# A change to a kernel

A Trainium2 kernel in raw Bass. Each change is traced through the code before it is run; then its result is given, and at the end why.

## The inputs

From the reference program:

~~~python
D_MODEL = 2048
BATCH = 1
SEQ = 256
DEPTH = 1
HEAD_DIM = 128
N_HEADS = D_MODEL // HEAD_DIM
MIX_W = N_HEADS * HEAD_DIM
A_HEADS = 3 * N_HEADS // 8
C_HEADS = N_HEADS // 4
B_HEADS = N_HEADS - A_HEADS - C_HEADS
A_W = A_HEADS * HEAD_DIM
B_W = B_HEADS * HEAD_DIM
C_W = C_HEADS * HEAD_DIM
DIL_PATTERNS = ((128, 1), (512, 4), (2048, 16))
BAND_BLK = 128
NSA_KV = 2
NSA_GROUP = B_HEADS // NSA_KV
KV_W = NSA_KV * HEAD_DIM
CMP_LEN = 32
CMP_STRIDE = 16
SLC_LEN = 64
SLC_TOPN = 8
NSA_WINDOW = 512
FORCE = 1e4
MOBA_BLK = 256
MOBA_TOPK = 3
GATHER_QBLK = 16
REL_BUCKETS = 32
REL_MAX_DIST = 1024
PEER_HEADS = 8
PEER_NKEYS = 128
PEER_EXPERTS = PEER_NKEYS * PEER_NKEYS
PEER_DQ = 256
PEER_TOPK = 16
PEER_TOKBLK = 128
PLE_DIM = 256
EPS = 1e-6
PROJ_SPLITS = (A_W, A_W, A_W, B_W, KV_W, KV_W, KV_W, KV_W, KV_W, KV_W, 3 * B_HEADS, C_W, C_W, C_W)
PROJ_COLS = sum(PROJ_SPLITS)
PROJ_BOUNDS = tuple(int(c) for c in np.cumsum(PROJ_SPLITS)[:-1])
_drawn_inputs = setup_inputs
def setup_inputs(seed: int = 0) -> dict:
    key = jax.random.key(seed)
    k = jax.random.split(key, 20)
    f32 = jnp.float32
    def nrm(kk, shape, scale):
        return jax.random.normal(kk, shape, f32) * scale
    return {
        'x': nrm(k[0], (BATCH, SEQ, D_MODEL), 1.0),
        'p': nrm(k[1], (DEPTH, BATCH, SEQ, PLE_DIM), 1.0),
        'ln_mix': 1.0 + nrm(k[2], (DEPTH, D_MODEL), 0.02),
        'w_in': nrm(k[3], (DEPTH, D_MODEL, PROJ_COLS), D_MODEL ** -0.5),
        'cmp_wk': nrm(k[4], (DEPTH, CMP_LEN, HEAD_DIM, HEAD_DIM), (CMP_LEN * HEAD_DIM) ** -0.5),
        'cmp_wv': nrm(k[5], (DEPTH, CMP_LEN, HEAD_DIM, HEAD_DIM), (CMP_LEN * HEAD_DIM) ** -0.5),
        'cmp_pos': nrm(k[6], (DEPTH, CMP_LEN, HEAD_DIM), 0.1),
        'out_norm': 1.0 + nrm(k[7], (DEPTH, MIX_W), 0.02),
        'w_out': nrm(k[8], (DEPTH, MIX_W, D_MODEL), MIX_W ** -0.5),
        'rel_bias': nrm(k[9], (REL_BUCKETS, N_HEADS), 0.5),
        'ln_ffn': 1.0 + nrm(k[10], (DEPTH, D_MODEL), 0.02),
        'peer_wq': nrm(k[11], (DEPTH, D_MODEL, PEER_HEADS * PEER_DQ), D_MODEL ** -0.5),
        'peer_keys': nrm(k[12], (DEPTH, PEER_HEADS, 2, PEER_NKEYS, PEER_DQ // 2), (PEER_DQ // 2) ** -0.5),
        'peer_u': nrm(k[13], (DEPTH, PEER_EXPERTS, D_MODEL), D_MODEL ** -0.5),
        'peer_v': nrm(k[14], (DEPTH, PEER_EXPERTS, D_MODEL), PEER_HEADS ** -0.5),
        'ln_ple': 1.0 + nrm(k[15], (DEPTH, D_MODEL), 0.02),
        'ple_gate': nrm(k[16], (DEPTH, D_MODEL, D_MODEL), D_MODEL ** -0.5),
        'ple_proj': nrm(k[17], (DEPTH, PLE_DIM, D_MODEL), PLE_DIM ** -0.5),
        'ln_final': 1.0 + nrm(k[18], (D_MODEL,), 0.02),
    }
def setup_inputs(seed=0):
    import zlib
    import numpy as np
    out = dict(_drawn_inputs(seed))
    spreads = {}
    factors = {'out_norm': 2.83, 'ln_ffn': 8.617, 'ln_ple': 64.0, 'ln_final': 8.126}
    for name, (base, spread) in spreads.items():
        noise = np.random.default_rng([zlib.crc32(name.encode()), seed]).standard_normal(out[name].shape)
        drawn = base * np.exp(spread * noise) if base else spread * noise
        out[name] = __import__('jax').numpy.asarray(drawn.astype(out[name].dtype))
    for name, factor in factors.items():
        out[name] = (out[name] * factor).astype(out[name].dtype)
    return out
~~~

## The kernel

This version passes the check below. Parts that the changes do not touch are left out, as marked.

~~~python
import math
import numpy as np
import concourse.bass as bass
from concourse import mybir
SEQ, D, HD = 256, 2048, 128
P = 128
TT = SEQ // P
KT = D // P
A_H, B_H, C_H, KV = 6, 6, 4, 2
NH = A_H + B_H + C_H
GROUP = B_H // KV
GATES = 3 * B_H
# ... lines 13 to 15 left out
PEER_H, NKEYS, TOPK = 8, 128, 16
PLE = 256
BUCKETS, MAX_DIST = 32, 1024
# ... lines 19 to 31 left out
IN_ORDER = [KC // 2, VC // 2, *range(QB // 2, KC // 2), KS // 2, VS // 2, KW // 2, VW // 2,
            *[(u + 2 * n) // 2 for n in range(A_H // 2) for u in (QA, KA, VA)],
            QC // 2, KCC // 2, QC // 2 + 1, KCC // 2 + 1, VCC // 2, VCC // 2 + 1]
AT_GROUP = {g: n for n, g in enumerate(IN_ORDER)}
Q_UNIT = [*range(QA, QA + A_H), *range(QB, QB + B_H), *range(QC, QC + C_H)]
SQ_UNIT = [*range(KA, KA + A_H), *range(KS, KS + B_H), *range(KCC, KCC + C_H)]
CHUNK_K, CHUNK_C = 8, 256
# ... lines 39 to 44 stand in the diff
VBLK = 3
VGATH = 672
VDENSE = D - VGATH
# ... lines 48 to 52 left out
RLEN = 384
def bias_table():
    dist = 255 - np.arange(RLEN)
# ... lines 56 to 60 left out
    out = np.zeros((BUCKETS + 2, NH + RLEN), np.float32)
    out[BUCKETS, :A_H] = 1.0
    out[BUCKETS + 1, A_H:NH] = 1.0
    out[bucket, NH + np.arange(RLEN)] = 1.0
    count = (dist <= 128).astype(int) + (dist % 4 == 0) + (dist % 16 == 0)
    dilated = np.where((dist >= 0) & (count > 0), np.log(np.maximum(count, 1)), NEG)
    out[BUCKETS, NH:] = dilated
# ... lines 68 to 83 left out
        self.eng, self.sem, self.n, self.base = eng, sem, 0, 0
# ... lines 85 to 93 left out
        self.before, self.per_turn = self.n, per_turn
# ... lines 95 to 98 left out
def build(nc, x, p, ln_mix, w_in, cmp_wk, cmp_wv, cmp_pos, out_norm, w_out, rel_bias, ln_ffn,
# ... lines 100 to 104 left out
    def at(name, offset, shape, dt=fp32):
        return nc.alloc_sbuf_tensor_at(name, shape, dt, offset=base + offset)
# ... lines 107 to 113 left out
    KB = 1024
    hres = at("hres", 0, [P, TT, D])
    xn = at("xn", 16 * KB, [P, TT, D])
# ... lines 117 to 120 left out
    gain = at("gain", 32 * KB, [P, D])
    bias = at("bias", 16 * KB, [P, NH, RLEN])
    raw = [at(f"raw{r}", (40 + 8 * r) * KB, [P, CHUNK_K, CHUNK_C]) for r in range(RING)]
    whi = [at(f"whi{b}", (72 + 8 * b) * KB, [P, CHUNK_K, CHUNK_C], f32r) for b in range(2)]
    wlo = [at(f"wlo{b}", (88 + 8 * b) * KB, [P, CHUNK_K, CHUNK_C], f32r) for b in range(2)]
# ... lines 126 to 129 left out
    sc = [at(f"sc{b}", o_att + b * 1536, [P, RLEN]) for b in range(2)]
    pb = [at(f"pb{b}", o_att + 3072 + b * 1536, [P, RLEN]) for b in range(3)]
    gatest = at("gatest", o_att + 3072, [GATES, SEQ])
    pts = [at(f"pts{b}", o_att + 7680 + b * 1536, [P, RLEN]) for b in range(2)]
# ... lines 134 to 139 stand in the diff
    keyst = at("keyst", 190 * KB, [P, 2 * PEER_H, NKEYS])
    scores = at("scores", 168 * KB, [P, TT * PEER_H, 2, NKEYS])
    keys = at("keys", 176 * KB, [P, 2 * PEER_H, HD])
    pproj = [at(f"pproj{k}", (160, 32)[k] * KB, [P, D]) for k in range(PLE // P)]
    pp_keep = at("pp_keep", 16 * KB, [P, TT, D])
    pp_made = at("pp_made", 56 * KB, [P, TT, D])
    ptile = at("ptile", 40 * KB, [P, TT, PLE])
# ... lines 147 to 153 stand in the diff
    hot1 = [[at(f"hot1_{t}_{b}", o_spread[t] + 2 * b * KB, [P, TOKB, NKEYS]) for b in range(HOTS[t])]
            for t in range(TT)]
# ... lines 156 to 165 left out
    pp = at("pp", 136 * KB, [P, TT, D])
    squares = at("squares", 160 * KB, [P, TT, D])
    sig = [at(f"sig{b}", (152 + 2 * b) * KB, [P, TT * CHUNK_C]) for b in range(2)]
    place, cursor = placer(172 * KB)
    wg = place("wg", [P, KT, GATES])
    wghi = place("wghi", [P, KT, GATES], f32r)
    wglo = place("wglo", [P, KT, GATES], f32r)
    tabl = place("tabl", [BUCKETS + 2, NH + RLEN])
    rvec = at("rvec", 152 * KB, [NH, RLEN])
# ... lines 175 to 230 left out
    bank = [banks[:, b, :] for b in range(8)]
# ... lines 232 to 237 left out
    ppdram = nc.dram_tensor("p_projected", (P, TT, D), fp32, kind="Internal").ap()
    def sem(name):
        return nc.alloc_semaphore(name)
# ... lines 241 to 256 left out
    stages = ["in", "out", "wq", "gate"]
    landed = [sem(f"weights_landed{r}") for r in range(RING)]
    hi_ready = {s: sem(f"{s}_whi") for s in stages if s != "wq"}
    lo_ready = {s: sem(f"{s}_wlo") for s in stages if s != "wq"}
# ... lines 261 to 272 stand in the diff
    sq_added = sem("squares_added")
# ... lines 274 to 280 left out
    fetched = [sem(f"rows_fetched{r}") for r in range(GRING)]
    eaten = sem("rows_used")
# ... lines 283 to 292 left out
    U_FETCHES = PEER_H * TT * TOPK // GRING
# ... lines 294 to 301 left out
    CALLS = calls()
# ... lines 303 to 330 left out
    WIDE_BANKS = {"out": [(0, 1), (4, 5)], "gate": [(0, 1), (3, 4)]}
# ... lines 332 to 344 left out
    with block:
        @block.sync
        def _(sp):
            sp.dma_start(gmix[:, :], gmix_in).then_inc(gain_in, 16)
            for c in range(XP):
                n, h = divmod(c, 2)
                col = IN_ORDER[n // 2] * CHUNK_C
                sp.dma_start(raw[n][:, h * XK:(h + 1) * XK, :], w_in[0, c * XK * P:(c + 1) * XK * P, col:col + CHUNK_C]
                             .rearrange("(k q) c -> q k c", q=P)).then_inc(landed[n] if h else half_in[n], 16)
                sp.dma_start(xraw[:, c * XK:(c + 1) * XK, :], xt[:, c * XK:(c + 1) * XK, :]).then_inc(xt_in[c], 16)
            def stream(stage, ngroups, after=None, between=None):
# ... lines 356 to 358 left out
                def turn(i, peeled, narrow=False):
                    for r in range(RING):
                        if not peeled:
                            sp.wait_ge(lo_ready[stage], i * RING + r - RING + 1)
                        elif after:
                            sp.wait_ge(lo_ready[after], 2 * NG[after] - RING + r + 1)
# ... lines 365 to 367 left out
                        if narrow:
                            sp.dma_start(raw[r][:, :, :], view[:, r % 2, :, bass.ds(col, CHUNK_C)])\
                                .then_inc(landed[r], 16)
                        else:
                            sp.dma_start(wide(raw[r]), wide_view[:, r, :, bass.ds(2 * i * CHUNK_C, 2 * CHUNK_C)])\
                                .then_inc(landed[r], 16)
                turn(0, True)
# ... lines 375 to 380 left out
                for i in range(1, ngroups // 2):
                    turn(i, False, narrow=i >= WIDE_TURNS)
            for n in range(IN_CHUNKS):
# ... lines 384 to 386 left out
                col = g * CHUNK_C + (GATES if g >= QC // 2 else 0)
                rows_ = slice(half * CHUNK_K * P, (half + 1) * CHUNK_K * P)
                if n >= 2:
                    sp.dma_start(raw[r][:, :, :], w_in[0, rows_, col:col + CHUNK_C].rearrange("(k q) c -> q k c", q=P))\
                        .then_inc(landed[r], 16)
                if n == 1:
                    sp.dma_start(wg[:, :, :], w_in[0, :, GATE_COL:GATE_COL + GATES].rearrange("(k q) c -> q k c", q=P))\
                        .then_inc(wg_in, 16)
                if n in CMP_LOAD_AT:
# ... lines 396 to 402 stand in the diff
                sp.wait_ge(s_pv, NC_)
                for tt in range(TT):
                    sp.dma_start(hres[:, tt, :], x[0, tt * P:(tt + 1) * P, :]).then_inc(x_in, 16)
            stream("out", NG["out"], after="in", between=x_once_more)
# ... lines 407 to 413 left out
            for j in range(WQ_PER * NG["wq"]):
# ... lines 415 to 423 stand in the diff
            sp.wait_ge(norm_done["ffn"], 1 + 4 * TT)
            sp.wait_ge(mm_done["wq"], WQ_PER * NG["wq"])
# ... lines 426 to 432 left out
            for c in range(VBODY):
# ... lines 434 to 436 left out
                if c == VRING - 1:
                    sp.wait_ge(pp_sb, 8 + TT)
                    sp.wait_ge(eaten, PEER_STEPS * TOPK)
# ... lines 440 to 445 left out
            stream("gate", NG["gate"])
# ... lines 447 to 454 left out
        def _(pool):
# ... lines 456 to 465 left out
            pool.dma_start(tabl[:, NH:], table[:, NH:]).then_inc(small_in, 16)
            pool.dma_start(tabl[BUCKETS:, 0:NH], table[BUCKETS:, 0:NH]).then_inc(small_in, 16)
            pool.dma_start(tabl[0:BUCKETS, 0:NH], rel_bias).then_inc(small_in, 16)
            pool.dma_start(posn[:, :], cmp_pos[0]).then_inc(small_in, 16)
            pool.dma_start(ongn[:, :], out_norm[0].rearrange("(h d) -> h d", d=HD)).then_inc(small_in, 16)
            for n, g in enumerate((ln_ffn, ln_ple)):
                pool.dma_start(gainn[n * KT:(n + 1) * KT, :], g[0].rearrange("(k q) -> k q", q=P)).then_inc(small_in, 16)
            def split_first_lo(stage):
# ... lines 474 to 480 stand in the diff
            pool.wait_ge(evac["in"], 2)
# ... lines 482 to 488 left out
            pool.wait_ge(r_out, 16)
            pool.wait_ge(tr_lo["mix"], KT)
            pool.wait_ge(tr_hi["mix"], KT)
            shift, heads = [NH * RLEN - 1, P], [RLEN, NH]
# ... lines 493 to 495 left out
            pool.dma_start(bias[:, :, P:RLEN], tile1).then_inc(bias_in, 16)
            pool.wait_ge(evac["in"], 6)
            pool.dma_start(bias[:, :, 0:P], tile0).then_inc(bias_in, 16)
# ... lines 499 to 528 left out
            def name_experts(s, b):
# ... lines 530 to 540 left out
                pool.tensor_copy(expert[b][:, :], bidxf[:, 1, :]).then_inc(routed, 1)
                ps.did(pool.tensor_copy(slot_row[:, slots], bidxf[:, 1, :]))
# ... lines 543 to 556 stand in the diff
                        pool.indirect_dma_start(dst[:, :], None, peer_u[0],
                                                bass.IndirectOffsetOnAxis(ap=expert[b][:, k:k + 1], axis=0))\
                            .then_inc(fetched[slot], 16)
                        if b == 0 or not last:
                            if k == PICK_AT:
                                unpack(s + 1)
                            if k == PICK_AT + 1:
                                look_up()
                            if k == PICK_AT + 2:
# ... lines 566 to 576 stand in the diff
                ps.enter(i - HALF, 2 * PICK_STEPS)
                fetch(i, False)
            ps.leave(PAIRS - 1 - HALF)
            fetch(PAIRS - 1, False, last=True)
# ... lines 581 to 584 left out
            def v_fetch(i, half, first=False, last=False):
# ... lines 586 to 589 left out
                for j in range(TT * count):
                    if first and j in FIRST_OVER_HOTS:
                        pool.wait_ge(hot2_ready, 2 * SPREADS)
                        pool.wait_ge(spread_sb[1], SPREADS)
                    if not first and j % TT == 0:
# ... lines 595 to 601 left out
            pool.wait_ge(eaten, PEER_STEPS * TOPK)
# ... lines 603 to 627 left out
            for g in range(NG["gate"] - 1):
                pool.wait_ge(ple_added, g + 1)
                cols = slice(g * CHUNK_C, (g + 1) * CHUNK_C)
                pool.tensor_tensor(xn[:, :, cols], hres[:, :, cols],
                                   gain[:, None, cols].broadcast_to([P, TT, CHUNK_C]), ALU.mult).then_inc(gained, 1)
        @block.scalar
        def _(act):
# ... lines 635 to 639 left out
            def half_high(c):
                n, h = divmod(c, 2)
                act.wait_ge(landed[n] if h else half_in[n], 16)
                ks = slice(h * XK, (h + 1) * XK)
                act.copy(whi[n][:, ks, :], raw[n][:, ks, :]).then_inc(hi_ready["in"] if h else half_hi, 1)
            def split_hi(stage, turn, r, peeled):
                act.wait_ge(landed[r], 16 * (TURNS_BEFORE[stage] + turn + 1))
                if not (peeled and r < 2):
                    act.wait_ge(mm_done[stage], RING * turn + r - 1)
                act.copy(whi[r % 2][:, :, :], raw[r][:, :, :]).then_inc(hi_ready[stage], 1)
            def run(stage, take, presplit=0, beside_first=None, beside=None, after_splits=None):
                def turn(i, peeled, last=False):
# ... lines 652 to 664 left out
                    split_hi(stage, i, 3, peeled)
                turns = NG[stage] // 2
                turn(0, True)
                with act.Fori(1, turns - 1) as i:
                    turn(i, False)
                turn(turns - 1, False, last=True)
# ... lines 671 to 675 left out
            act.copy(zsum[0][:, 0:1], ones[:, 0:1])
# ... lines 677 to 684 left out
            def root_x():
                act.wait_ge(norm_root["mix"], 1)
# ... lines 687 to 693 stand in the diff
                act.wait_ge(evac["in"], n)
                act.wait_ge(rstd_tr, 2)
                for t in range(TT):
                    last = act.activation(pr[:, 2 * g:2 * g + 2, t * P:(t + 1) * P],
                                          acc[:, t * 2 * P:(t + 1) * 2 * P].rearrange("p (u c) -> p u c", u=2),
                                          ACT.Copy, scale=rstd[:, t:t + 1])
                last.then_inc(evac["in"], 1)
            def exps(c):
                w = RLEN if CALLS[c][5] == "full" else NCMP0 + NCMP
# ... lines 703 to 706 left out
                for tt, cols in ((0, slice(0, w0)), (1, slice(w0, w))):
                    act.activation(pb[c % 3][:, cols], sc[c % 2][:, cols], ACT.Exp, bias=negmax[c % 2][:, tt:tt + 1],
                                   accum_out=zsum[c % 2][:, tt:tt + 1]).then_inc(s_prob, 1)
            def copy_pt(c):
# ... lines 711 to 713 left out
                rows_, w = (P, RLEN) if CALLS[c][5] == "full" else (NCMP, SEQ)
                act.copy(pts[c % 2][0:rows_, 0:w], bank[4][0:rows_, 0:w]).then_inc(s_pts, 1)
            def head_out(c):
                h = LAST[c]
                act.wait_ge(s_pv, c + 1)
                act.copy(pr[:, Q_UNIT[h], :], bank[6 + HEAD_ORD[h] % 2][:, 0:SEQ]).then_inc(s_ot, 1)
# ... lines 720 to 728 left out
            def y_high(n):
                m = Y_ORDER.index(n)
                a, b = GROUPS[n]
                act.wait_ge(y_ready, sum(GROUPS[k][1] - GROUPS[k][0] for k in Y_ORDER[:m + 1]))
                act.copy(xthi[:, a:b, :], heads(n, Q_UNIT)).then_inc(y_hi, 1)
            square_x()
            for j in range(IN_CHUNKS + 1):
# ... lines 736 to 743 left out
                if j + 2 == IN_CHUNKS:
# ... lines 745 to 752 stand in the diff
                    copy_pt(CALL_AT[j - 1])
# ... lines 754 to 761 left out
            act.wait_ge(mm_done["in"], IN_CHUNKS)
# ... lines 763 to 767 left out
            def rows_hi(g):
                act.wait_ge(tr_done["ffn"], g + 1)
                for u in range(2):
                    k = 2 * g + u
                    act.activation(xf[:, k, :], bank[2 + g % 2][:, u * SEQ:(u + 1) * SEQ], ACT.Copy,
# ... lines 773 to 799 left out
            def take_queries(g):
                act.wait_ge(mm_done["wq"], WQ_PER * (g + 1))
                if g >= 4:
                    act.wait_ge(sc_mm, g - 3)
                act.copy(qt[:, g % 4, :, :], bank[g % 2][:, :].rearrange("p (u t) -> p u t", u=2)).then_inc(evac["wq"], 1)
# ... lines 805 to 821 left out
            def copy_x(tt):
                act.copy(xps[tt][:, :], xn[:, tt, :]).then_inc(x_copied, 1)
# ... lines 824 to 827 left out
            def gelu(turn, b):
                act.wait_ge(eaten, (2 * turn + b + 1) * TOPK)
# ... lines 830 to 836 left out
            def first_tile_queries(g):
                act.wait_ge(first_queries, g + 1)
                act.copy(qt[:, g, :, 0:P], bank[g][:, 0:2 * P].rearrange("p (u t) -> p u t", u=2)).then_inc(first_sb, 1)
# ... lines 840 to 843 left out
            def second_tile_queries(g):
                act.wait_ge(mm_done["wq"], WQ_PER * (g + 1))
                act.copy(qt[:, g, :, P:SEQ], bank[3 - g][:, 0:2 * P].rearrange("p (u t) -> p u t", u=2))\
                    .then_inc(evac["wq"], 1)
# ... lines 848 to 876 left out
            for k in range(PLE // P):
                act.wait_ge(pt2_mm, k + 1)
                act.copy(ptt[:, k, :], bank[2 + k][:, 0:SEQ]).then_inc(pt2_sb, 1)
            for n in range(8):
                act.wait_ge(pp_mm, n + 1)
                tt, cb = n // 4, n % 4
                act.copy(pp_made[:, tt, cb * 512:(cb + 1) * 512], bank[n % 2][:, :]).then_inc(pp_sb, 1)
# ... lines 884 to 888 left out
            for tt in range(TT):
                act.copy(pp_keep[:, tt, :], pp_made[:, tt, :]).then_inc(pp_sb, 1)
# ... lines 891 to 928 left out
            act.copy(tsl[0][:, :, :], bank[5][:, 0:3 * P].rearrange("p (a t) -> p a t", a=3)).then_inc(tsl_sb[0], 1)
# ... lines 930 to 936 left out
            act.copy(tsl[1][:, :, :], bank[5][:, 0:3 * P].rearrange("p (a t) -> p a t", a=3)).then_inc(tsl_sb[1], 1)
# ... lines 938 to 941 left out
            def v_halves(i, r, peeled=False):
# ... lines 943 to 952 left out
                act.copy(vhi[r % 2][:, :], vraw[r % VRING][:, :]).then_inc(vhi_ready, 1)
# ... lines 954 to 982 left out
            def sigmoid_out(group, parity):
                act.wait_ge(mm_done["gate"], products_for(group))
                first = isinstance(group, int) and group == 0
# ... lines 986 to 1001 left out
            act.wait_ge(ple_added, NG["gate"])
# ... lines 1003 to 1006 left out
            act.wait_ge(gained, NG["gate"] - 1)
            for tt in range(TT):
                act.mul(xn[:, tt, 0:D // 2], xn[:, tt, 0:D // 2], rstd[:, tt:tt + 1]).then_inc(fin_done[0], 1)
        @block.vector
        def _(dve):
# ... lines 1012 to 1042 left out
            def root_x():
                dve.wait_ge(xt_ss, 2)
                dve.tensor_scalar(rstdb[:, :], bank[5][:, 0:SEQ], 1.0 / D, EPS, ALU.mult, ALU.add)\
# ... lines 1046 to 1049 left out
            def take_scaled(n):
                g, acc = IN_ORDER[n], bank[n % 2]
                dve.wait_ge(mm_done["in"], 2 * n + 2)
# ... lines 1053 to 1056 left out
                dve.tensor_tensor(pr[:, 2 * g:2 * g + 2, :], acc[:, :].rearrange("p (u t) -> p u t", u=2),
                                  rstdb[:, None, :].broadcast_to([P, 2, SEQ]), ALU.mult).then_inc(evac["in"], 1)
            def small_copies():
                dve.wait_ge(small_tr, 3)
                dve.tensor_copy(post[:, :], bank[6][:, 0:CMP_LEN]).then_inc(small_sb, 1)
# ... lines 1062 to 1072 stand in the diff
                                  ALU.subtract).then_inc(lo_ready["in"], 1)
            def biased(c):
# ... lines 1075 to 1078 left out
                if kind == "full":
                    w, w0 = RLEN, P
                    spans = [(slice(0, RLEN), bias[:, bh, :])]
                else:
                    w, w0 = NCMP0 + NCMP, NCMP0
                    spans = [(slice(0, w0), bias[:, bh, CMP_LEN - 1:P:CMP_STRIDE]),
                             (slice(w0, w), bias[:, bh, P + CMP_LEN - 1:RLEN:CMP_STRIDE])]
# ... lines 1086 to 1089 left out
                for tt, cols in ((0, slice(0, w0)), (1, slice(w0, w))):
# ... lines 1091 to 1122 left out
            def y_both(n):
                a, b = GROUPS[n]
                dve.wait_ge(mm_done["in"], IN_CHUNKS)
                dve.wait_ge(y_ready, sum(GROUPS[k][1] - GROUPS[k][0] for k in Y_ORDER[:Y_ORDER.index(n) + 1]))
# ... lines 1127 to 1141 left out
            for j in range(IN_CHUNKS):
# ... lines 1143 to 1147 left out
                if j in CALL_AT:
                    if CALL_AT[j] == 0:
                        dve.wait_ge(bias_in, 32)
                    biased(CALL_AT[j])
                if j + 2 < IN_CHUNKS:
                    in_lo(j + 2)
# ... lines 1154 to 1162 stand in the diff
                    out_lo(0)
# ... lines 1164 to 1173 stand in the diff
                        dve.tensor_copy(ksb[:, kv, :], bank[2 + kv][0:KV * NCMP, 0:HD]).then_inc(cmp_sb, 1)
                if j == CMP_TR_AT[0]:
                    dve.wait_ge(cmp_tr, 1)
                    for kv, dst in enumerate((kct, vct)):
                        dve.tensor_copy(dst[:, :, :], bank[4][:, kv * P:kv * P + KV * NCMP]
                                        .rearrange("p (g n) -> p g n", g=KV)).then_inc(cmp_sb, 1)
                if j == CMP_TR_AT[1]:
                    dve.wait_ge(cmp_tr, 2)
# ... lines 1182 to 1198 left out
            def add_mixer(group, parity):
                dve.wait_ge(mm_done["out"], products_for(group))
# ... lines 1201 to 1256 left out
            def tile1_hots(i, m, peeled):
                q = 4 * i + m
                if not peeled:
# ... lines 1260 to 1264 left out
            def coefficients(s, b):
# ... lines 1266 to 1268 left out
                dve.wait_ge(gelu_ready, s + 1)
# ... lines 1270 to 1276 stand in the diff
                    r = ring[k % GRING]
                    dve.scalar_tensor_tensor(out=r[:, :], in0=r[:, :], scalar=1.0, in1=xps[tt][:, :], op0=ALU.mult,
                                             op1=ALU.mult, accum_out=dots[b][:, k:k + 1]).then_inc(eaten, 1)
                    if k == 4 and not first:
                        coefficients(s - 1, 1 - b)
                    if not last:
                        if k == 0:
                            best_keys(s + 1, False)
                        if k == 1:
                            next_keys()
                            all_keys(s + 1)
                        if k == 2:
                            pairs_of_keys()
                            best_pairs(s + 1, False)
                        if k == 3:
                            next_pairs()
                        if k == 4:
                            all_pairs()
                        if k == 5:
                            split_pairs(s + 1)
# ... lines 1297 to 1318 left out
            dve.wait_ge(norm_sq["ffn"], TT * NG["out"])
            st.did(dve.tensor_reduce(ssq[:, :], ssqs[:, :, :], AX.X, ALU.add))
            st.wait()
            dve.tensor_scalar(ssq[:, :], ssq[:, :], 1.0 / D, EPS, ALU.mult, ALU.add).then_inc(norm_root["ffn"], 1)
# ... lines 1323 to 1334 left out
            all_pairs()
# ... lines 1336 to 1342 stand in the diff
            with dve.Fori(2, HALF) as i:
                st.enter(i - 2, 2 * STEP_WORK)
                for b in range(2):
                    peer_step(i, b, 0, ring=early_rows)
            st.leave(HALF - 2)
            dve.wait_ge(x_copied, TT)
            with dve.Fori(HALF, PAIRS - 1) as i:
                st.enter(i - HALF, 2 * STEP_WORK)
                for b in range(2):
                    peer_step(i, b, 1)
            st.leave(PAIRS - 1 - HALF)
            peer_step(PAIRS - 1, 0, 1)
            peer_step(PAIRS - 1, 1, 1, last=True)
            coefficients(PEER_STEPS - 1, 1)
            dve.wait_ge(eaten, PEER_STEPS * TOPK)
# ... lines 1358 to 1406 left out
            def ple_root():
                dve.wait_ge(norm_sq["ple"], TT)
                dve.tensor_scalar(ssq[:, :], ssq[:, :], 1.0 / D, EPS, ALU.mult, ALU.add).then_inc(norm_root["ple"], 1)
# ... lines 1410 to 1438 left out
            dve.wait_ge(ple_sq, TT * NG["gate"])
            st.did(dve.tensor_reduce(ssq[:, :], ssqs[:, :, :], AX.X, ALU.add))
            st.wait()
            dve.tensor_scalar(ssq[:, :], ssq[:, :], 1.0 / D, EPS, ALU.mult, ALU.add).then_inc(fin_root, 1)
# ... lines 1443 to 1445 left out
            dve.wait_ge(gained, NG["gate"] - 1)
# ... lines 1447 to 1453 left out
        def _(pe):
            def wide_chunk(stage, i, r):
# ... lines 1456 to 1461 left out
                for k in range(CHUNK_K // 2):
                    kk = r * CHUNK_K // 2 + k
# ... lines 1464 to 1470 left out
                last.then_inc(mm_done[stage], 1)
            def chunk(stage, i, r):
                acc = bank[WIDE_BANKS[stage][i % 2][r // 2]]
# ... lines 1474 to 1476 left out
                for k in range(CHUNK_K):
                    kk = r % 2 * CHUNK_K + k
                    for u in range(2):
# ... lines 1480 to 1483 left out
                        dst = acc[:, u * SEQ:(u + 1) * SEQ]
                        parts = [(xthi[:, kk, cols], hi[:, k, :]), (xthi[:, kk, cols], lo[:, k, :]),
                                 (xtlo[:, kk, cols], hi[:, k, :])]
                        for n, (a, b) in enumerate(parts):
                            last = pe.matmul(dst, a, b, start=start and n == 0, stop=stop and n == 2,
                                             skip_group_check=True)
                last.then_inc(mm_done[stage], 1)
# ... lines 1491 to 1498 left out
            def small_products():
                pe.wait_ge(const_ready, 4)
                pe.wait_ge(small_in, 112)
                pe.transpose(bank[6][:, 0:CMP_LEN], posn[:, :], ident[0:CMP_LEN, 0:CMP_LEN]).then_inc(small_tr, 1)
# ... lines 1503 to 1509 stand in the diff
                if j < 2:
# ... lines 1511 to 1515 left out
                for k in range(CHUNK_K):
                    kk = half * CHUNK_K + k
                    if j < 2:
                        pe.wait_ge(tr_lo["mix"], kk + 1)
# ... lines 1520 to 1523 left out
                    for u in range(2):
                        cols = slice(u * P, (u + 1) * P)
                        if g in V_GROUPS:
                            parts = [(xthi[:, kk, cols], hi[:, k, :]), (xthi[:, kk, cols], lo[:, k, :]),
                                     (xtlo[:, kk, cols], hi[:, k, :])]
                        else:
                            parts = [(hi[:, k, cols], xthi[:, kk, :]), (hi[:, k, cols], xtlo[:, kk, :]),
                                     (lo[:, k, cols], xthi[:, kk, :])]
                        for m, (a, b) in enumerate(parts):
                            last = pe.matmul(acc[:, u * SEQ:(u + 1) * SEQ], a, b,
                                             start=half == 0 and k == 0 and u == 0 and m == 0,
# ... lines 1535 to 1553 stand in the diff
                    pe.wait_ge(xcmp_ready, 2 * KV)
                per = CMP_LEN // CMP_PARTS
# ... lines 1556 to 1562 left out
            def transpose_compressed():
# ... lines 1564 to 1567 left out
                last.then_inc(cmp_tr, 1)
            def transpose_compressed_values():
# ... lines 1570 to 1572 left out
                last.then_inc(cmp_tr, 1)
# ... lines 1574 to 1618 left out
            def values(c):
                _, _, v, _, h, kind, _, first, final = CALLS[c]
# ... lines 1621 to 1643 left out
            for j in range(IN_CHUNKS + 1):
# ... lines 1645 to 1656 left out
                    transpose_compressed()
                if j == CMP_TR_AT[1]:
# ... lines 1659 to 1665 stand in the diff
                if j - 2 in CALL_AT:
                    values(CALL_AT[j - 2])
# ... lines 1668 to 1673 left out
            pe.wait_ge(evac["in"], NG["in"])
# ... lines 1675 to 1697 left out
            for n in range(4):
# ... lines 1699 to 1703 left out
                if n == 1:
                    transpose_rows(NG["out"] - 1)
# ... lines 1706 to 1711 left out
            def key_scores(g):
                pe.wait_ge(evac["wq"], g + 1)
# ... lines 1714 to 1716 left out
                tile_scores(g, 1).then_inc(sc_mm, 1)
            def first_scores(g):
# ... lines 1719 to 1732 stand in the diff
                    acc = bank[(g, 3 - g)[tt]]
                    if g == 1 and tt == 1:
                        pe.wait_ge(sc_sb, TT)
                    for r in range(WQ_PER):
                        if tt == 0:
                            queries_landed(g, r)
                        for k in range(WQ_K):
                            kk = WQ_K * r + k
                            if g == 0 and tt == 0 and kk % 4 == 0:
                                pe.wait_ge(tr_hi["ffn"], kk + 4)
                            if tt == 1 and kk == 2:
                                first_scores(g)
                            if g == 1 and tt == 0 and kk == 2:
                                key_scores(0)
                            last = queries(acc, WQ_PER * g + r, k, kk, slice(tt * P, (tt + 1) * P))
                        if tt == 1:
                            last.then_inc(mm_done["wq"], 1)
                    if tt == 0:
                        last.then_inc(first_queries, 1)
            for g in range(2, NG["wq"]):
                for r in range(WQ_PER):
                    queries_landed(g, r)
                    if r == 0:
                        pe.wait_ge(evac["wq"], g - 1)
# ... lines 1757 to 1763 stand in the diff
            pe.wait_ge(p_in, 16)
            for k in range(PLE // P):
# ... lines 1766 to 1778 left out
            def transpose_slots(tt):
                pe.wait_ge(coef_ready, (tt + 1) * PEER_H)
                cols = slice(tt * SLOTS, (tt + 1) * SLOTS)
                for a, src in enumerate((slot_idx[:, 0, cols], slot_idx[:, 1, cols], slot_coef[:, cols])):
                    last = pe.transpose(bank[5][:, a * P:(a + 1) * P], src, ident[:, :])
                last.then_inc(tsl_mm[tt], 1)
            def spread_group(tt, i, m, peeled):
# ... lines 1786 to 1867 left out
def kernel(**inputs):
# ... lines 1869 to 1878 left out
    wq = inputs["peer_wq"][0].reshape(WQ_PER, WQ_K, P, PEER_H, CHUNK_C).transpose(2, 3, 0, 1, 4)\
# ... lines 1880 to 1891 left out
~~~

## The check

Each version is built for the chip and then run in the instruction-level simulator with its race detector on. The run must end, and the outputs must be finite and agree with the reference within bounds. A version can fail by a data race, a semaphore race, a deadlock, NaN or inf, wrong values, a read of memory that it has not written, or a refusal by the build. The simulator fills memory that was never written with NaN and refuses most reads of bytes that still belong to an earlier tile. The race detector takes semaphore waits and drains, with what follows from them, as order. Queue order serves between TensorE's matmuls and transposes, except in the row-tile case below; on another engine it does not order a compute instruction's write after an earlier compute instruction's read, whatever the distance. It also counts as data races, when nothing orders them, two engines on one PSUM bank and 32-partition quadrant, reads included; two matmuls from different row tiles of one tiling mode into one bank and quadrant; and two Pool instructions in which different Q7 cores both read or both write the same 16 partitions, the cores being counted from each operand's start partition. A wait on an engine's compute instruction covers its earlier compute instructions. Most reads of SBUF or PSUM bytes last written under another tensor's name are refused, padding included.

## Change 1, to the kernel above

~~~diff
--- before.py
+++ after.py
@@ -39,6 +39,7 @@
 XP, XK = 4, 4
 WQ_K, WQ_RING = 8, 4
 WQ_PER = KT // WQ_K
+WQ_AHEAD = 4
 RING = 4
 GRING = 8
 SLOTS = PEER_H * TOPK
@@ -134,6 +135,7 @@
     wcmp = [at("wk_cmp", 136 * KB, [P, CMP_LEN, HD]), at("wv_cmp", 172 * KB, [P, CMP_LEN, HD])]
     orms = at("orms", 184 * KB, [P, 3, SEQ])
     wqraw = [at(f"wqraw{r}", (40, 48, 56, 152)[r] * KB, [P, WQ_K, CHUNK_C]) for r in range(WQ_RING)]
+    wq_ahead = [at(f"wq_ahead{r}", (72, 88, 80, 96)[r] * KB, [P, WQ_K, CHUNK_C]) for r in range(WQ_AHEAD)]
     xf = at("xf", 136 * KB, [P, KT, SEQ])
     fsq = [at(f"fsq{b}", (168 + 2 * b) * KB, [P, TT, CHUNK_C]) for b in range(4)]
     qt = at("qt", 64 * KB, [P, 4, 2, SEQ])
@@ -147,7 +149,8 @@
     ptt = at("ptt", 42 * KB, [P, PLE // P, SEQ])
     spread = at("spread", 32 * KB, [P, TT, NKEYS, P])
     rows = [at(f"rows{r}", (96 + 8 * r) * KB, [P, D]) for r in range(GRING)]
-    early_rows = rows[:5] + [at(f"early_rows{r}", (72 + 8 * (r - 5)) * KB, [P, D]) for r in range(5, GRING)]
+    early_rows = [at(f"early_rows{r}", (72, 88, 80)[r] * KB, [P, D]) for r in range(3)] + rows[0:5]
+    step0_rows, late_rows = 2 * rows[1:5], rows[5:8] + rows[0:5]
     HOTS = [2, 4]
     o_spread = [190 * KB, 160 * KB]
     tsl = [at("tsl0", 198 * KB, [P, 3, P]), at("tsl1", 201 * KB, [P, 3, P])]
@@ -261,12 +264,16 @@
     mm_done = {s: sem(f"{s}_products") for s in stages}
     evac = {s: sem(f"{s}_evacuated") for s in stages}
     NG = {"in": UNITS * P // CHUNK_C, "out": D // CHUNK_C, "wq": D // CHUNK_C, "gate": D // CHUNK_C}
-    TURNS_BEFORE = {s: sum(NG[t] // 2 for t in stages[:n]) for n, s in enumerate(stages)}
+    TURNS = {t: NG[t] // 2 for t in stages}
+    TURNS["wq"] -= WQ_AHEAD // WQ_RING
+    TURNS_BEFORE = {s: sum(TURNS[t] for t in stages[:n]) for n, s in enumerate(stages)}
+    ahead_in = [sem(f"query_weights_ahead{n}") for n in range(2)]
     small_tr, small_sb = sem("small_transposed"), sem("small_copied")
-    r_mm, r_sb, r_out, bias_in = sem("r_mm"), sem("r_sb"), sem("r_out"), sem("bias_in")
+    r_made, r_out, bias_in = sem("bias_by_head_made"), sem("r_out"), sem("bias_in")
     r_small = sem("r_small")
-    gate_hi, gate_lo, gate_mm, gate_sig = sem("gate_hi"), sem("gate_lo"), sem("gate_mm"), sem("gate_sig")
-    gate_tr, gate_sb, cmp_tr = sem("gates_transposed"), sem("gates_copied"), sem("cmp_values_transposed")
+    gate_split, gate_stage = sem("gate_weights_split"), sem("gate_stages")
+    GATE_MM, GATE_SCALED, GATE_SIG, GATE_TR, GATE_SB = 1, 2, 3, 4, 5
+    cmp_tr = sem("cmp_values_transposed")
     xcmp_ready, cmp_mm, cmp_sb = sem("xcmp_ready"), sem("cmp_mm"), sem("cmp_sb")
     s_score, s_biased, s_prob, s_norm = sem("scores_ready"), sem("biased"), sem("probs"), sem("probs_normalised")
     s_pt, s_pts, s_pv, s_ot = sem("probs_transposed"), sem("probs_t_copied"), sem("pv_done"), sem("head_out")
@@ -396,7 +403,7 @@
                     kv, part = divmod(CMP_LOAD_AT.index(n), 2)
                     ls = slice(part * CMP_LEN // 2, (part + 1) * CMP_LEN // 2)
                     if kv == 1 and part == 0:
-                        sp.wait_ge(gate_mm, 1)
+                        sp.wait_ge(gate_stage, GATE_MM)
                     sp.dma_start(wcmp[kv][:, ls, :], (cmp_wk, cmp_wv)[kv][0, ls].rearrange("l d e -> d l e"))\
                         .then_inc(wcmp_in, 16)
             def x_once_more():
@@ -415,9 +422,14 @@
                 slot = j % WQ_RING
                 if j < WQ_RING:
                     sp.wait_ge(lo_ready["out"], 2 * NG["out"] - RING + j + 1)
-                if j >= WQ_RING:
-                    sp.wait_ge(mm_done["wq"], j - WQ_RING + 1)
-                if j == WQ_RING + 2:
+                elif j < WQ_RING + WQ_AHEAD:
+                    n = j - WQ_RING
+                    sp.wait_ge(mm_done["out"], 2 * NG["out"] - 1 + n // 2)
+                    sp.dma_start(wq_ahead[n][:, :, :], wq_packed[:, j, :, :]).then_inc(ahead_in[n // 2], 16)
+                    continue
+                else:
+                    sp.wait_ge(mm_done["wq"], j - WQ_RING - WQ_AHEAD + 1)
+                if j == WQ_RING + WQ_AHEAD:
                     sp.wait_ge(norm_done["ffn"], 1 + 4 * TT)
                     pproj_load(1)
                 sp.dma_start(wqraw[slot][:, :, :], wq_packed[:, j, :, :]).then_inc(landed[slot], 16)
@@ -474,7 +486,7 @@
                 pool.wait_ge(hi_ready[stage], 1)
                 pool.tensor_tensor(wlo[0][:, :, :], raw[0][:, :, :], whi[0][:, :, :].bitcast(fp32), ALU.subtract)\
                     .then_inc(lo_ready[stage], 1)
-            pool.wait_ge(r_sb, 1)
+            pool.wait_ge(r_made, 2)
             pool.dma_start(rsmall.rearrange("o (h l) -> (o h) l", h=NH), rvec[:, :]).then_inc(r_small, 16)
             pool.wait_ge(r_small, 16)
             pool.dma_start(rdram, rsmall.broadcast_to([P, NH * RLEN])).then_inc(r_out, 16)
@@ -543,14 +555,19 @@
                 ps.wait_apart()
                 pool.wait_ge(routed, s + 1)
             PICK_STEPS = 11
-            def fetch(pairs, peeled, last=False, ring=rows):
+            def fetch(pairs, peeled, last=False, rings=2 * [late_rows]):
                 for b in range(2):
-                    s = pairs * 2 + b
+                    s, ring = pairs * 2 + b, rings[b]
                     if not peeled and b == 0:
                         pool.nop(nofuse=True)
                     for k in range(TOPK):
                         slot = k % GRING
-                        if not (peeled and b == 0 and k < GRING):
+                        if peeled and b == 0:
+                            if k >= GRING // 2:
+                                pool.wait_ge(eaten, k - GRING // 2 + 1)
+                        else:
+                            if peeled and k < WQ_AHEAD:
+                                pool.wait_ge(mm_done["wq"], WQ_RING + WQ_AHEAD)
                             pool.wait_ge(eaten, s * TOPK + k - GRING + 1)
                         pool.nop(nofuse=True)
                         dst = ring[slot]
@@ -566,11 +583,11 @@
                                 name_experts(s + 1, 1 - b)
             pool.wait_ge(routed, 1)
             pool.wait_ge(mm_done["out"], 2 * NG["out"])
-            fetch(0, True, ring=early_rows)
-            fetch(1, False, ring=early_rows)
+            fetch(0, True, rings=[step0_rows, early_rows])
+            fetch(1, False, rings=2 * [early_rows])
             with pool.Fori(2, HALF) as i:
                 ps.enter(i - 2, 2 * PICK_STEPS)
-                fetch(i, False, ring=early_rows)
+                fetch(i, False, rings=2 * [early_rows])
             ps.leave(HALF - 2)
             pool.wait_ge(mm_done["wq"], WQ_PER * NG["wq"])
             with pool.Fori(HALF, PAIRS - 1) as i:
@@ -687,7 +704,7 @@
                 act.activation(rstdb[:, :], rstdb[:, :], ACT.Sqrt).then_inc(norm_root["mix"], 1)
             def gate_weights_hi():
                 act.wait_ge(wg_in, 16)
-                act.copy(wghi[:, :, :], wg[:, :, :]).then_inc(gate_hi, 1)
+                act.copy(wghi[:, :, :], wg[:, :, :]).then_inc(gate_split, 1)
             def take(n):
                 g, acc = IN_ORDER[n], bank[n % 2]
                 act.wait_ge(mm_done["in"], 2 * n + 2)
@@ -745,8 +762,8 @@
                     act.wait_ge(mm_done["in"], IN_CHUNKS - 1)
                     split_hi("out", 0, 0, True)
                 if j == GATE_AT:
-                    act.wait_ge(gate_mm, 2)
-                    act.activation(gatest[:, :], gatest[:, :], ACT.Sigmoid).then_inc(gate_sig, 1)
+                    act.wait_ge(gate_stage, GATE_SCALED)
+                    act.activation(gatest[:, :], gatest[:, :], ACT.Sigmoid).then_inc(gate_stage, 1)
                 if j in CALL_AT:
                     exps(CALL_AT[j])
                 if j - 1 in CALL_AT:
@@ -1062,11 +1079,11 @@
                 dve.tensor_copy(ongt[:, :], bank[6][:, CMP_LEN:CMP_LEN + NH]).then_inc(small_sb, 1)
                 dve.tensor_copy(gaint[:, :, :], bank[6][:, CMP_LEN + NH:CMP_LEN + NH + 2 * KT]
                                 .rearrange("p (n k) -> p n k", n=2)).then_inc(small_sb, 1)
-                dve.wait_ge(r_mm, 1)
-                dve.tensor_copy(rvec[:, :], bank[7][0:NH, 0:RLEN]).then_inc(r_sb, 1)
-                dve.wait_ge(gate_hi, 1)
+                dve.wait_ge(r_made, 1)
+                dve.tensor_copy(rvec[:, :], bank[7][0:NH, 0:RLEN]).then_inc(r_made, 1)
+                dve.wait_ge(gate_split, 1)
                 dve.tensor_tensor(wglo[:, :, :], wg[:, :, :], wghi[:, :, :].bitcast(fp32), ALU.subtract)\
-                    .then_inc(gate_lo, 1)
+                    .then_inc(gate_split, 1)
             def in_lo(n):
                 dve.wait_ge(hi_ready["in"], n + 1)
                 dve.tensor_tensor(wlo[n % 2][:, :, :], raw[n % RING][:, :, :], whi[n % 2][:, :, :].bitcast(fp32),
@@ -1154,9 +1171,9 @@
                 if j == 0:
                     small_copies()
                 if j == GATE_AT:
-                    dve.wait_ge(gate_mm, 1)
+                    dve.wait_ge(gate_stage, GATE_MM)
                     dve.tensor_tensor(gatest[:, :], bank[7][0:GATES, 0:SEQ], rstdb[0:GATES, :], ALU.mult)\
-                        .then_inc(gate_mm, 1)
+                        .then_inc(gate_stage, 1)
                     dve.wait_ge(rstd_tr, 1)
                     dve.tensor_copy(rstd[:, :], bank[5][:, SEQ:SEQ + TT * P:P]).then_inc(rstd_tr, 1)
                 if j + 2 == IN_CHUNKS:
@@ -1164,10 +1181,10 @@
                 if j in CALL_AT:
                     normalise(CALL_AT[j])
                 if j == GATE_TR_AT:
-                    dve.wait_ge(gate_tr, 1)
+                    dve.wait_ge(gate_stage, GATE_TR)
                     dve.tensor_copy(gates[:, :, :], bank[7][:, SEQ:SEQ + TT * GATES].rearrange("p (t g) -> p t g", t=TT))\
-                        .then_inc(gate_sb, 1)
-                    dve.wait_ge(gate_sb, 1)
+                        .then_inc(gate_stage, 1)
+                    dve.wait_ge(gate_stage, GATE_SB)
                 if j == CMP_AT[-1]:
                     dve.wait_ge(cmp_mm, 1)
                     for kv in range(2):
@@ -1270,7 +1287,7 @@
                 dve.scalar_tensor_tensor(out=slot_coef[:, bass.ds(s * TOPK, TOPK)], in0=gel[b][:, :],
                                          scalar=gsum[b][:, :], in1=gexp[b][:, :], op0=ALU.mult, op1=ALU.mult)\
                     .then_inc(coef_ready, 1)
-            def peer_step(turn, b, tt, first=False, last=False, ring=rows):
+            def peer_step(turn, b, tt, first=False, last=False, ring=late_rows):
                 s = 2 * turn + b
                 for k in range(TOPK):
                     dve.wait_ge(fetched[k % GRING], (s * (TOPK // GRING) + k // GRING + 1) * 16)
@@ -1336,7 +1353,7 @@
             split_pairs(0)
             name_first_experts()
             dve.wait_ge(x_copied, 1)
-            peer_step(0, 0, 0, first=True, ring=early_rows)
+            peer_step(0, 0, 0, first=True, ring=step0_rows)
             peer_step(0, 1, 0, ring=early_rows)
             peer_step(1, 0, 0, ring=early_rows)
             peer_step(1, 1, 0, ring=early_rows)
@@ -1503,7 +1520,7 @@
                 pe.transpose(bank[6][:, CMP_LEN:CMP_LEN + NH], ongn[:, :], ident[0:NH, 0:NH]).then_inc(small_tr, 1)
                 pe.transpose(bank[6][:, CMP_LEN + NH:CMP_LEN + NH + 2 * KT], gainn[:, :], ident[0:2 * KT, 0:2 * KT])\
                     .then_inc(small_tr, 1)
-                pe.matmul(bank[7][0:NH, 0:RLEN], tabl[:, 0:NH], tabl[:, NH:], start=True, stop=True).then_inc(r_mm, 1)
+                pe.matmul(bank[7][0:NH, 0:RLEN], tabl[:, 0:NH], tabl[:, NH:], start=True, stop=True).then_inc(r_made, 1)
             def in_chunk(j):
                 n, half = j // 2, j % 2
                 g, acc, hi, lo = IN_ORDER[n], bank[n % 2], whi[j % 2], wlo[j % 2]
@@ -1535,19 +1552,19 @@
                                              stop=half == 1 and k == CHUNK_K - 1 and m == 2, skip_group_check=True)
                 last.then_inc(mm_done["in"], 1)
             def gate_products():
-                pe.wait_ge(gate_lo, 1)
-                pe.wait_ge(r_sb, 1)
+                pe.wait_ge(gate_split, 2)
+                pe.wait_ge(r_made, 2)
                 for k in range(KT):
                     for n, (a, b) in enumerate([(wghi, xthi), (wghi, xtlo), (wglo, xthi)]):
                         last = pe.matmul(bank[7][0:GATES, 0:SEQ], a[:, k, :], b[:, k, :],
                                          start=k == 0 and n == 0, stop=k == KT - 1 and n == 2)
-                last.then_inc(gate_mm, 1)
+                last.then_inc(gate_stage, 1)
             def transpose_gates():
-                pe.wait_ge(gate_sig, 1)
+                pe.wait_ge(gate_stage, GATE_SIG)
                 for tt in range(TT):
                     last = pe.transpose(bank[7][:, SEQ + tt * GATES:SEQ + (tt + 1) * GATES],
                                         gatest[:, tt * P:(tt + 1) * P], ident[0:GATES, 0:GATES])
-                last.then_inc(gate_tr, 1)
+                last.then_inc(gate_stage, 1)
             def compress(part):
                 if part == 0:
                     pe.wait_ge(wcmp_in, 64)
@@ -1659,7 +1676,7 @@
                     transpose_compressed_values()
                 if j in CALL_AT:
                     if CALL_AT[j] == 0:
-                        pe.wait_ge(gate_sb, 1)
+                        pe.wait_ge(gate_stage, GATE_SB)
                     score(CALL_AT[j])
                 if j - 1 in CALL_AT:
                     transpose_probs(CALL_AT[j - 1])
@@ -1719,14 +1736,22 @@
                 pe.wait_ge(first_sb, g + 1)
                 pe.wait_ge(kt_sb, 4)
                 tile_scores(g, 0).then_inc(first_sc, 1)
-            def queries(acc, slot, k, kk, tokens):
+            def query_weights(j):
+                if WQ_RING <= j < WQ_RING + WQ_AHEAD:
+                    return wq_ahead[j - WQ_RING]
+                return wqraw[j % WQ_RING]
+            def queries(acc, j, k, kk, tokens):
                 n = len(range(SEQ)[tokens])
                 for u in range(2):
-                    last = pe.matmul(acc[:, u * n:(u + 1) * n], wqraw[slot][:, k, u * P:(u + 1) * P], xf[:, kk, tokens],
+                    last = pe.matmul(acc[:, u * n:(u + 1) * n], query_weights(j)[:, k, u * P:(u + 1) * P], xf[:, kk, tokens],
                                      start=kk == 0 and u == 0, stop=kk == KT - 1, skip_group_check=True)
                 return last
             def queries_landed(g, r):
-                pe.wait_ge(landed[(WQ_PER * g + r) % WQ_RING], 16 * (TURNS_BEFORE["wq"] + g // 2 + 1))
+                j = WQ_PER * g + r
+                if WQ_RING <= j < WQ_RING + WQ_AHEAD:
+                    pe.wait_ge(ahead_in[(j - WQ_RING) // 2], 32)
+                else:
+                    pe.wait_ge(landed[j % WQ_RING], 16 * (TURNS_BEFORE["wq"] + max(j - WQ_AHEAD, j % WQ_RING) // WQ_RING + 1))
             pe.wait_ge(evac["out"], NG["out"])
             for g in range(2):
                 for tt in range(TT):
@@ -1757,7 +1782,7 @@
                     for k in range(WQ_K):
                         if WQ_K * r + k == 4:
                             key_scores(g - 1)
-                        last = queries(bank[g % 2], (WQ_PER * g + r) % WQ_RING, k, WQ_K * r + k, slice(0, SEQ))
+                        last = queries(bank[g % 2], WQ_PER * g + r, k, WQ_K * r + k, slice(0, SEQ))
                     last.then_inc(mm_done["wq"], 1)
             key_scores(NG["wq"] - 1)
             pe.wait_ge(sc_sb, TT * PEER_H)
~~~

### Trace

**Step 1. Hunks, in order.**
- Constants: `WQ_AHEAD = 4`.
- Layout: `wq_ahead[0..3]` at 72, 88, 80 and 96 KB, 8 KB each (8*256*4).
- Rings: `early_rows` becomes 72, 88, 80 KB and then `rows[0:5]`. `step0_rows` is `rows[1:5]` twice, and `late_rows` is `rows[5:8] + rows[0:5]`.
- Semaphores: `TURNS["wq"]` goes from 4 to 3, and `ahead_in[0..1]` is new. `r_mm/r_sb` merge into `r_made`, `gate_hi/gate_lo` into `gate_split`, and four gate semaphores into `gate_stage`.
- SP: the compression load waits on `gate_stage`. The query-weight loop gains a branch for j = 4..7 and a new wait for j >= 8, and `pproj_load(1)` moves to j = 8.
- Pool: `r_made` wait, a per-step ring list in `fetch`, new waits in steps 0 and 1.
- ACT and DVE: renamed gate and r semaphores. `peer_step` defaults to `late_rows`, and step 0 uses `step0_rows`.
- PE: renamed semaphores, `query_weights(j)`, `queries` taking j, a new `queries_landed`.

**Step 2. Merged semaphores.** `r_made`: the PE matmul gives 1. DVE waits 1 and its copy gives 2. Pool and `gate_products` wait 2. `gate_split`: ACT gives 1, DVE waits 1 and gives 2, PE waits 2. `gate_stage`: PE 1, DVE waits 1 and gives 2, ACT waits `GATE_SCALED` = 2 and gives 3, PE waits 3 and gives 4, DVE waits 4 and gives 5, then DVE and PE wait 5. Could two increments meet one wait? Each increment follows a wait on the one before, so the values arrive in one order only. SP's wait for 1 is met first by the products.

**Step 3. Space for the look-ahead.** 72 and 88 KB are `whi[0]` and `wlo[0]`; 80 and 96 KB are `whi[1]` and `wlo[1]`. NG["out"] = 8, so there are 16 products. For n = 0, 1 SP waits `mm_done["out"]` for 15, meaning chunk 14 (r = 2, halves `[0]`) has been read. For n = 2, 3 it waits for 16, which covers chunk 15 (halves `[1]`). The Trainium skill's page on TensorE says matmuls start and complete in program order, so those counts cover all earlier reads. `qt` ends at 72 KB (64 + 8), so it does not touch the buffer. How `chunk` picks its half is in left-out lines; the printed `split_hi` uses `r % 2`.

**Step 4. Landing counts of the look-ahead.** `ahead_in[0]` takes j = 4 and 5, and PE waits for 32, the full total of both. `ahead_in[1]` takes j = 6 and 7 in the same way. A partial count from either DMA cannot reach 32. `query_weights(4..7)` returns `wq_ahead[0..3]`, matching the destinations.

**Step 5. Row rings, step 0.** k = 0..3 write 104, 112, 120 and 128 KB with no `eaten` wait, after `mm_done["out"]` 16. k = 4 goes to `rows[1]` again and waits `eaten` >= 1, so row 0 is used. k = 8 waits 5 and the buffer's last row was k = 4. k = 15 waits 12, last row k = 11. All correct.

**Step 6. Step 1 and later.** Does step 1 overwrite look-ahead weights? k = 0..3 (72, 88, 80, 96 KB) wait `mm_done["wq"]` for 8. PE gives 4 after g = 0, 1, 6 after g = 2, and 8 after g = 3, which is j = 7. That closes it. k = 4 goes to `rows[1]` and waits `eaten` >= 13, and its last user was k = 12. k = 7 waits 16, last user k = 15. In step 2 the ring is plain eight-deep. In the late half slots 0..2 move to 136, 144 and 152 KB, behind the wait for all 16 products, and slots 3..7 keep their buffers.

**Step 7. Could Pool's wait for 8 deadlock?** The products up to j = 7 need the loads for j <= 7, `evac["wq"]` and key scores. SP issues j = 4..7 on `mm_done["out"]` alone. Of the query products, step 0 on DVE needs only those of g = 0, 1. Printed lines show no cycle; ACT's order in lines 848 to 876 is left out.

**Step 8. Counts on `landed`.** Per slot the wq stage now posts j = 0..3, 8..11, 12..15: three turns, matching `TURNS["wq"]` = 3. PE's formula gives j = 3: max(-1, 3)//4 + 1 = 1, j = 8: 4//4 + 1 = 2, j = 12: 8//4 + 1 = 3. The numbers fit the order of issue.

**Step 9. SP's reuse of `wqraw`.** The wait is `sp.wait_ge(mm_done["wq"], j - WQ_RING - WQ_AHEAD + 1)`, the slot `j % WQ_RING`.
- j = 8: slot 0, waits 1. The last content was j = 0, and product 1 is g = 0, r = 0, tt = 1, after the tile-0 pass. Good.
- j = 9, 10, 11: wait 2, 3, 4; the last contents were j = 1, 2, 3. Good.
- j = 12: slot 0, waits 12 - 8 + 1 = 5. The last content is j = 8, not j = 4, since j = 4 lives in `wq_ahead[0]`.

Product 5 is j = 4. Product 9 is the one that reads j = 8.

**Step 10. Does anything else hold back j = 12?** Between the two issues SP waits mm_done 1, then `norm_done["ffn"]` (before j = 8's own DMA), then 2, 3, 4 and 5. None concerns `landed[0]` or product 9. For j = 8 to 12 the loop body has no other printed wait; the call to `pproj_load(1)` comes before j = 8's DMA. So once product 5 is counted, SP starts DMA j = 12 into `wqraw[0]`. PE still has j = 5, 6, 7 ahead of its read of j = 8. The same holds for j = 13 (waits 6, needs 10), 14 (7, needs 11) and 15 (8, needs 12).

**Step 11. Consequences.** DMA j = 12 writes the bytes that DMA j = 8 wrote, and the Trainium skill's DMA page says two DMAs through the same engine or queue are not ordered without a completion semaphore. That is an unordered write after write. The reads of product 9 are also unordered with write 12, so PE may multiply j = 12's weights as j = 8's. In addition, `landed[0]` can receive increments of both, so PE's wait for turn 2 can be met by a mixture. That semaphore fault is checked only when PE reaches g = 4, after product 8, while write 12 may start at product 5.

**Step 12. Ranking.** The rings, the merged semaphores and the look-ahead buffers hold in printed lines. The wait for j = 12..15 is four products short on every schedule. The first meeting is expected to be DMA 12 against DMA 8, or against PE's read, in `wqraw[0]`: a data race. The semaphore race on `landed` and wrong values come behind it.

Verdict before the run: it fails with a data race (chance of passing: 3 in 100).

### Result

The version failed with a data race.

~~~text
RaceCondition: Single-core race (core 0)
WRITE(wqraw0_79) without proper synchronization with prior op WRITE(wqraw0_79) that updates weights_landed0 to 288, but this WRITE only waited on weights_landed0 >= 272. Both are SDMA packets (numbered per (queue, engine) ring, over the whole run, in the order their producers registered them): prior is packets on HWDGE queue of SP (qSPDynamicHW) engines 0,1,2,3,4,5,6,7,8,9,10,11,12,13,14,15 (#88 on engine 0); current is packets on HWDGE queue of SP (qSPDynamicHW) engines 0,1,2,3,4,5,6,7,8,9,10,11,12,13,14,15 (#92 on engine 0): same ring (engine 0), but no packet from #88 up to (not including)  [cut]
Prior Instruction I-381 :  SP DMACopy out=[dt.float32@wqraw0_79_set:[[2048, 128], [1, 2048]]] in=[dt.float32@peer_wq_packed_dram_set+16384:[[32768, 128], [1, 2048]]] queue=qSPDynamicHW mode=Copy oob_is_err=True cce_op=AluOpType.bypass single_packet=False ant_dge_precooked=True  update:S[weights_landed0]+=16
Current Instruction I-389 :  SP DMACopy wait:S[wq_products]>=5 out=[dt.float32@wqraw0_79_set:[[2048, 128], [1, 2048]]] in=[dt.float32@peer_wq_packed_dram_set+24576:[[32768, 128], [1, 2048]]] queue=qSPDynamicHW mode=Copy oob_is_err=True cce_op=AluOpType.bypass single_packet=False ant_dge_precooked=True  update:S[weights_landed0]+=16
~~~

## Trying a fix

Step 9 found it, with steps 10 and 11: I-389 is the load j = 12, waiting for 5 products; I-381 is j = 8, which brings weights_landed0 to 288. Only product 9 closes j = 8, so j = 12 to 15 need counts 9 to 12.

~~~diff
--- before.py
+++ after.py
@@ -429,5 +429,6 @@
                     continue
                 else:
-                    sp.wait_ge(mm_done["wq"], j - WQ_RING - WQ_AHEAD + 1)
+                    skipped = WQ_AHEAD if j < 2 * WQ_RING + WQ_AHEAD else 0
+                    sp.wait_ge(mm_done["wq"], j - WQ_RING - skipped + 1)
                 if j == WQ_RING + WQ_AHEAD:
                     sp.wait_ge(norm_done["ffn"], 1 + 4 * TT)
~~~

Loads 8 to 11 keep counts 1 to 4; loads 12 to 15 now wait for 9 to 12, the products that read loads 8 to 11. Those products wait for their landings, so both the buffer and the semaphore are ordered. Product 9 needs no load after load 8, so no cycle arises here. What remains is a hidden fault in the row rings, or a deadlock at Pool's wait for 8 through left-out ACT lines. Chance of passing: 86 in 100.

The patched version passed the check.

The run confirms that counts 9 to 12 close the fault for loads 12 to 15, and that no second fault or deadlock shows; the patched version was not run on a chip. The patch cures the fault with no order beyond what each slot's last reader requires. It gives up only the overlap of those four loads with products they must follow; the look-ahead and rings stay. No other printed place needs mending.

## Why change 1 failed

The case turns on two rules. A later DMA's write is not ordered after an earlier DMA's write, even on one queue; the Trainium skill's DMA page asks for a wait on the first one's completion semaphore. A buffer may be refilled only after its last reader. Before the change `j - WQ_RING + 1` gave both for each load after the first four: the product that it counted had waited for the slot's previous landing. On a chip the hazard is real: the writes may interleave, and PE could multiply by load 12's weights instead of load 8's (not run).

The trace in hindsight. Steps 9 to 11 decided it. One slip: step 10 says "Between the two issues SP waits mm_done 1, then `norm_done["ffn"]`". Both waits stand before load 8's own DMA; between the issues are only the waits for 2, 3, 4 and 5. The conclusion is unchanged.

Steps 3 and 7 rested partly on left-out lines (the half `chunk` reads, ACT's order). The patched version keeps the rings, merged semaphores and look-ahead loads, so under the checker those doubts close.

The second fault, mixed increments on `landed[0]`, is real by the order of the printed lines in the failing version, though no run reported it. There load 12's increment follows neither PE's wait nor the increments which that wait counts. In the patched version load 12 waits for product 9, which follows PE's wait.

To carry over. When a look-ahead diverts some items of a ring to other buffers, recompute for each later load which item last used its slot and which product reads it. An offset right for the first turn after the diversion can be short by the diverted count on the next.
